# A change to a kernel

A Trainium2 kernel in Tile. Each change is traced through the code before it is run; then its result is given, and at the end why.

## The inputs

From the reference program:

~~~python
D_MODEL = 1024
BATCH = 1
SEQ = 256
DEPTH = 2
HEAD_DIM = 64
N_HEADS_DIFF = 4
N_HEADS_FOX = 4
N_HEADS_SB = 4
N_HEADS_DSA = 4
N_IDX_HEADS = 8
IDX_DIM = 64
TOPK_MAX = 256
ROPE_THETA = 500000.0
ROPE_DIM = HEAD_DIM // 4
Q_BLOCK = 128
D_FF = 2816
N_BRANCH = 4
NORM_EPS = 1e-6
SUBLN_EPS = 1e-5
W_DIFF = N_HEADS_DIFF * 2 * HEAD_DIM
W_FOX = N_HEADS_FOX * HEAD_DIM
W_SB = N_HEADS_SB * HEAD_DIM
W_DSA = N_HEADS_DSA * HEAD_DIM
IN_SPLITS = (
    W_DIFF, W_DIFF, W_DIFF,
    W_FOX, W_FOX, W_FOX, N_HEADS_FOX,
    W_SB, W_SB, W_SB,
    W_DSA, W_DSA, W_DSA, N_IDX_HEADS * IDX_DIM, IDX_DIM, N_IDX_HEADS,
)
IN_WIDTH = sum(IN_SPLITS)
DEPTH_2 = 1
CTX_LEN = 256
GRID_W = 64
H_A = 4
DK_A = 128
DV_A = 128
C_A = H_A * DV_A
SHORT_CONV = 5
CHUNK = 64
H_B = 8
N_B = 64
C_B = H_B * N_B
LORA_W = 64
LORA_A = 64
LORA_G = 128
A_COLS = 4 * C_A + 4 * H_A
B_COLS = 3 * C_B + 2 * LORA_W + 2 * LORA_A + LORA_G
IN_COLS = A_COLS + B_COLS + 2 * D_MODEL
N_GROUPS = 4
TOP_K = 2
def setup_inputs(seed=0):
    out = dict(first_inputs(seed))
    for name, value in second_inputs(seed + 1).items():
        if name != "x":
            out[name + "_2"] = value
    return out
def setup_inputs(seed=0):
    import zlib
    import numpy as np
    out = dict(_drawn_inputs(seed))
    spreads = {}
    factors = {'ffn1_norm': 3.379,
     'mix_norm': 2.924,
     'lam_q2': 7.79,
     'lam_k2': 3.192,
     'diff_gain': 5.582,
     'b_gate': 8.0,
     'ffn2_norm': 4.225,
     'ada_b_2': 5.162,
     'norm_mix_g_2': 3.646,
     'gdn_a_log_2': 3.123,
     'gdn_onorm_g_2': 7.61,
     'rwkv_w2_2': 6.528,
     'rwkv_a0_2': 8.0,
     'rwkv_k_k_2': 35.024,
     'rwkv_k_a_2': 4.048,
     'rwkv_lnx_g_2': 64.0,
     'rwkv_lnx_b_2': 64.0,
     'router_grp_b_2': 200.0,
     'router_exp_b_2': 56.832,
     'c_ctx_2': 4.399,
     'norm_ffn_g_2': 8.0,
     'router_grp_2': 4.484,
     'router_exp_2': 4.494,
     'moe_w_gate_2': 4.345,
     'moe_w_up_2': 4.003,
     'moe_w_down_2': 4.021}
    for name, (base, spread) in spreads.items():
        noise = np.random.default_rng([zlib.crc32(name.encode()), seed]).standard_normal(out[name].shape)
        drawn = base * np.exp(spread * noise) if base else spread * noise
        out[name] = __import__('jax').numpy.asarray(drawn.astype(out[name].dtype))
    for name, factor in factors.items():
        out[name] = (out[name] * factor).astype(out[name].dtype)
    return out
~~~

## The kernel

This version passes the check below. Parts that the changes do not touch are left out, as marked.

~~~python
import math
from contextlib import ExitStack, contextmanager, nullcontext
import concourse.bass as bass
import concourse.tile as tile
from concourse import mybir
F32 = mybir.dt.float32
F32R = mybir.dt.float32r
I32 = mybir.dt.int32
AF = mybir.ActivationFunctionType
OP = mybir.AluOpType
AX = mybir.AxisListType
PSUM = bass.MemoryType.PSUM
P = 128
# ... lines 14 to 19 left out
        self.pool, self.raw, self.nraw, self.part, self.npart = pool, raw, nraw, part, npart
class Core:
    def __init__(self, ctx, tc):
        self.tc = tc
        self.nc = nc = tc.nc
# ... lines 25 to 31 stand in the diff
        nc.vector.memset(self.ones, 1.0)
        self.ident = c.tile([P, P], F32, name="ident")
        nc.gpsimd.affine_select(self.ident, self.ones, pattern=[[1, P]], base=0, channel_multiplier=-1,
                                compare_op=OP.is_equal, fill=0.0)
        self.mhalf = c.tile([P, 1], F32, name="mhalf")
        nc.vector.memset(self.mhalf, -0.5)
    def pool(self, name, side="left", bufs=1):
        return self.tc.tile_pool(name=name, bufs=bufs, side=side, reuse_waits="tile")
    @contextmanager
    def use(self, W=None, **banks):
        was = self.W, self.banks
        self.W, self.banks = W or self.W, dict(self.banks, **banks)
        yield
        self.W, self.banks = was
# ... lines 46 to 51 stand in the diff
        for s in shape[1:]:
            n *= s
        assert n <= W.raw
        t = W.pool.tile([P, n], F32, tag="raw", name="raw", bufs=W.nraw, padded_shape=[P, W.raw])
        v = t
        if len(shape) == 3:
            v = t.rearrange("p (a b) -> p a b", a=shape[1])
        elif len(shape) == 4:
            v = t.rearrange("p (a b c) -> p a b c", a=shape[1], b=shape[2])
        self.nc.sync.dma_start(out=v, in_=src)
        return v
    def split_w(self, view):
        nc, W = self.nc, self.W
        shape = list(view.shape)
        h = W.pool.tile(shape, F32R, tag="wh", name="wh", bufs=W.npart)
        l = W.pool.tile(shape, F32R, tag="wl", name="wl", bufs=W.npart)
        nc.scalar.activation(h, view, AF.Copy)
# ... lines 69 to 75 left out
    def rstd(self, pool, ss, n, eps, name):
        nc = self.nc
        shape = list(ss.shape)
        v = pool.tile(shape, F32, tag=name + "v", name=name + "v")
        nc.vector.tensor_scalar(v, ss, 1.0 / n, eps, op0=OP.mult, op1=OP.add)
        r = pool.tile(shape, F32, tag=name, name=name)
        nc.gpsimd.tensor_tensor(r, v, self.mhalf.to_broadcast(shape), op=OP.pow)
        return r
    def mask(self, pool, name, keep, fill, step, op):
        m = pool.tile([P, P], F32, name=name)
        self.nc.vector.memset(m, keep)
        self.nc.gpsimd.affine_select(m, m, pattern=[[step, P]], base=0, channel_multiplier=-step,
                                     compare_op=op, fill=fill)
# ... lines 89 to 92 left out
    def split(self, h, l, src, eng=None):
        nc = self.nc
        return (nc.scalar.activation(h, src, AF.Copy),
                nc.vector.tensor_tensor(l, src, h.bitcast(F32), op=OP.subtract))
    @contextmanager
    def behind(self, *ins):
        with ExitStack() as s:
# ... lines 100 to 105 stand in the diff
            s = pool.tile([P, 512], F32, tag="sq", name="sq", bufs=1) if sq is None else sq[q]
            self.nc.scalar.activation(s, vs[q], AF.Square, scale=1.0 / 32, accum_out=ss[:, q:q + 1])
        return ss
    def pow(self, pool, v, name):
# ... lines 110 to 117 left out
    def norm_pair(self, pool, x, rs, A, B=None, keep=None, save=None):
        nc = self.nc
        keep = keep or self.np
        hh = keep.tile([P, KC, T], F32R, tag="hh", name="hh")
        hl = keep.tile([P, KC, T], F32R, tag="hl", name="hl")
        for t in range(2):
            ts = slice(t * P, t * P + P)
            xn = [pool.tile([P, 512], F32, tag="xn", name="xn", bufs=4) for _ in range(2)]
# ... lines 126 to 128 left out
            for j in range(2):
                js = slice(4 * j, 4 * j + 4)
                if B is None:
# ... lines 132 to 138 left out
            if save is not None:
# ... lines 140 to 145 left out
    def gates(self, pool, b, h, w_gate, bias, ths=None):
        out = []
        for d in range(0, KC, 2):
            if d % 4 == 0:
                th = pool.tile([P, 4, T], F32, tag="th", name="th", bufs=3) if ths is None else ths[d // 4]
# ... lines 151 to 157 left out
            for j in range(2):
                bb = 0.0 if bias is None else bias[:, b * KC + d + j:b * KC + d + j + 1]
                self.nc.scalar.activation(th[:, d % 4 + j], pg[:, j], AF.Tanh, scale=0.5, bias=bb)
        return out
    def branch(self, y, w_br, th, merged, first):
        nc = self.nc
        kc = y[0].shape[1]
        nd = 16 // kc
        for blk in range(KC // nd):
            wb = self.raw(w_br[:, blk * nd * P:(blk + 1) * nd * P].rearrange("(c p) f -> p c f", p=P), [P, kc, nd * P])
            for half in range(2):
                ws = self.split_w(wb[:, :, half * nd * 64:(half + 1) * nd * 64])
                for i in range(nd // 2):
# ... lines 171 to 176 left out
                    if d % 2 == 1:
                        m = merged[:, d - 1:d + 1]
                        t = th[d // 4][:, (d - 1) % 4:(d - 1) % 4 + 2]
                        if first:
                            nc.vector.scalar_tensor_tensor(m, t, 1.0, pb, op0=OP.add, op1=OP.mult)
                        else:
# ... lines 183 to 189 stand in the diff
            for t in range(2):
                ts = slice(t * P, t * P + P)
                with self.behind(*([last] if c2 == 3 and t == 1 else [])):
                    for ci in range(2):
                        c = 2 * c2 + ci
                        for hf in range(2):
                            hs = slice(hf * 512, hf * 512 + 512)
                            last = self.mm3(acc[t][hf], (m[0][:, c, ts], m[1][:, c, ts]),
                                            (ws[ci][0][:, hs], ws[ci][1][:, hs]), c == 0, c == KC - 1)
        return acc
class Rows:
    def __init__(self, k):
        self.k, self.items, self.at = k, [], {}
    def add(self, name, ap, n):
        self.items.append((name, ap, n // P))
    def place(self):
        pos = 0
        for name, _, n in self.items:
# ... lines 208 to 233 left out
class Block1:
    NF = 22
    SPL = dict(aq=0, ak=512, av=1024, bq=1536, bk=1792, bv=2048, bf=2304, cq=2308, ck=2564, cv=2820,
# ... lines 237 to 246 left out
        self.g = self.cp.tile([P, 2, 512], F32, name="gain", tag="gain")
        self.k.nc.sync.dma_start(out=self.g.rearrange("p a b -> p (a b)"), in_=bcast_rows(self.a[name][l], D))
    def norm_T(self, *ahead):
        k = self.k
        with k.tc.tile_pool(name="nt", bufs=1, reuse_waits="tile") as p, k.use(s=k.banks["g"]):
# ... lines 252 to 256 left out
    def add_x(self, acc, f):
        nc = self.k.nc
        for t in range(2):
            for h in range(2):
                xs = self.x[:, t, h * 512:(h + 1) * 512]
                nc.vector.scalar_tensor_tensor(xs, acc[t][h], f, xs, op0=OP.mult, op1=OP.add)
    def ffn(self, ahead_gain, w_gu, w_down, beside=None, after=None):
        k, nc = self.k, self.k.nc
        with k.tc.tile_pool(name="ffn", bufs=2, reuse_waits="tile") as fp:
            wx = Weights(fp, 2048, 2, 0, 0)
            F = w_down.shape[0]
# ... lines 268 to 271 left out
                return wr, k.raw(w_down[f2 * 256:(f2 + 1) * 256].rearrange("(c p) d -> p c d", p=P), [P, 2, D], wx)
            ahead = loads(0)
            h = self.norm_T(*ahead_gain)
            ins, ins0 = k.norm_ins, k.norm_ins0
# ... lines 276 to 282 stand in the diff
                    ts = slice(t * P, t * P + P)
                    with k.behind(*([i] if t == 1 and len(fs) > 1 else [])):
                        for (f, uh, ul, _), w in zip(fs, ws):
                            for hf in range(2):
                                hs = slice(hf * 512, hf * 512 + 512)
                                i = k.mm3(acc[t][hf], (uh[:, ts], ul[:, ts]), (w[0][:, hs], w[1][:, hs]),
                                          f == 0, f == nf - 1)
            def first(wr):
                ph = [k.ps("g", [P, 2, 256], "ph") for _ in range(2)]
                parts = [(q, c4) for q in range(2) for c4 in range(2)]
                for grp in (parts[:3], parts[3:]):
                    ws = []
                    for q, c4 in grp:
                        with k.behind(*(ins0 if (q, c4) != (0, 0) else [])):
# ... lines 297 to 304 left out
                us = [[fp.tile([P, T], F32R, tag=tag, name=tag, bufs=3) for tag in ("uh", "ul")] for _ in range(2)]
# ... lines 306 to 320 left out
            for f2 in range(1, nf // 2):
                wr, wd = loads(f2)
                for fi in range(2):
# ... lines 324 to 333 left out
                    nc.scalar.activation(uh, sg, AF.Copy)
# ... lines 335 to 340 left out
            self.add_x(acc, 0.5)
            if after is not None:
                with k.behind(*ins):
# ... lines 344 to 346 left out
class Mixer(Block1):
    def setup(self):
# ... lines 349 to 352 left out
        with k.tc.tile_pool(name="mset", bufs=1, reuse_waits="tile") as p:
# ... lines 354 to 374 left out
            nc.scalar.activation(n, ang, AF.Abs)
# ... lines 376 to 379 left out
            for l in range(L):
# ... lines 381 to 388 left out
                nc.scalar.activation(e, e, AF.Exp)
# ... lines 390 to 402 left out
        for b in (0, HD):
            nc.gpsimd.affine_select(self.sel[b:b + HD], self.sel[b:b + HD], pattern=[[1, 4], [0, P]], base=0,
                                    channel_multiplier=-1, compare_op=OP.is_equal, fill=0.0)
# ... lines 406 to 410 left out
    def proj_tok(self, h, w, start, n, tag="tk", bufs=4, ahead=2):
        k, nc = self.k, self.k.nc
        acc = [k.ps("g", [P, 512], "acc") for _ in range(2)]
        wr = None
        for c0 in range(0, KC, ahead):
            ws = {}
            for c in range(c0, min(c0 + ahead, KC), 2):
                if c % 4 == 0:
                    wr = k.raw(w[c * P:(c + 4) * P, start:start + n].rearrange("(c p) f -> p c f", p=P), [P, 4, n])
                with k.behind(*(k.norm_ins0 if ahead > 2 and c else [])):
                    ws[c] = k.split_w(wr[:, c % 4:c % 4 + 2])
            for t in range(2):
                ts = slice(t * P, t * P + P)
                for c in ws:
                    for ci in range(2):
                        k.mm3(acc[t][:, :n], (h[0][:, c + ci, ts], h[1][:, c + ci, ts]), (ws[c][0][:, ci], ws[c][1][:, ci]),
                              c + ci == 0, c + ci == KC - 1)
        o = self.mp.tile([P, 2, n], F32, tag=tag, name="tok", bufs=bufs)
        nc.scalar.activation(o[:, 0], acc[0][:, :n], AF.Copy)
        nc.vector.tensor_copy(o[:, 1], acc[1][:, :n])
        return o
    def proj_feat(self, h, w, start, nch, scale=None):
        k, nc = self.k, self.k.nc
        o = self.mp.tile([P, nch, T], F32, tag="ft", name="feat", bufs=4)
        for f2 in range(nch // 2):
# ... lines 436 to 441 left out
            nc.scalar.activation(o[:, 2 * f2:2 * f2 + 2], pg, AF.Copy)
        return o
    def rope(self, tk, off, nh):
        nc = self.k.nc
        for t in range(2):
# ... lines 447 to 450 left out
            cs = self.cos[:, t].rearrange("p a b -> p (a b)").unsqueeze(1).to_broadcast([P, nh, 16])
            nc.gpsimd.tensor_tensor(m1, x, cs, op=OP.mult)
            for s in range(2):
                sn = self.sin[:, t, s].unsqueeze(1).to_broadcast([P, nh, 8])
                nc.gpsimd.tensor_tensor(m2[:, :, 8 * s:8 * s + 8], v[:, :, 8 - 8 * s:16 - 8 * s], sn, op=OP.mult)
            nc.gpsimd.tensor_tensor(x, m1, m2, op=OP.add)
    def to_feat(self, tk, off, n):
# ... lines 458 to 460 left out
        for c2 in range((nch + 1) // 2):
# ... lines 462 to 470 left out
            else:
                nc.scalar.activation(o[:w, 2 * c2:2 * c2 + m], pt[:w, :m], AF.Copy)
        return o
    def logits(self, q, qo, kk, ko, b, t, fox=False, mask=None):
# ... lines 475 to 483 left out
        if mask is None:
            dg = lg[:, :, t * P:nk]
            nc.vector.tensor_tensor(dg, dg, self.cmask.unsqueeze(1).to_broadcast([P, 2, P]), op=OP.add)
        else:
            dg = lg[:, :, :nk]
            nc.vector.tensor_tensor(dg, dg, mask[:, :nk].unsqueeze(1).to_broadcast([P, 2, nk]), op=OP.add)
        return lg
    def softexp(self, lg, t, cq=None):
# ... lines 492 to 495 left out
        if cq is None:
# ... lines 497 to 502 left out
        for i in range(2):
            nc.scalar.activation(pe[:, i, :nk], lg[:, i, :nk], AF.Exp, scale=0.125, bias=mx[:, i:i + 1],
# ... lines 505 to 508 left out
    def transP(self, pn):
# ... lines 510 to 515 left out
        nc.scalar.activation(o, pt, AF.Copy)
# ... lines 517 to 520 left out
    def attn_diff(self, q, kk, v, l):
        k, nc, ap_ = self.k, self.k.nc, self.ap_
        py = [k.ps("a", [P, 4, P], "py") for _ in range(2)]
        for h2 in range(2):
# ... lines 525 to 535 left out
            for i in range(2):
# ... lines 537 to 539 left out
                nc.tensor.matmul(py[0][:, h], pT[:, 0:P], v[:, 0, vs], start=True, stop=True)
                nc.tensor.matmul(py[1][:, h], pT[:, P:2 * P], v[:, 0, vs], start=True, stop=False)
                nc.tensor.matmul(py[1][:, h], pT[:, 2 * P:], v[:, 1, vs], start=False, stop=True)
# ... lines 543 to 545 left out
        for t in range(2):
            nc.scalar.activation(y[:, t], py[t], AF.Copy)
# ... lines 548 to 550 left out
        for t in range(2):
            nc.gpsimd.tensor_tensor(y[:, t], y[:, t], r[:, t].unsqueeze(2).to_broadcast([P, 4, P]), op=OP.mult)
        yh, yl = self.y_pair(4)
        g = self.dgain[:, l:l + 1]
        for h2 in range(2):
# ... lines 556 to 559 left out
            nc.scalar.activation(yh[:, 2 * h2:2 * h2 + 2], pt, AF.Copy, scale=g)
# ... lines 561 to 563 left out
    def pv_pair(self, pTs, v, off, yh, yl, pr):
        k, nc = self.k, self.k.nc
        py = k.ps("s", [P, T], "pyv")
        for i in range(2):
            h = 2 * pr + i
            vs = slice(off + h * HD, off + (h + 1) * HD)
            o = py[i * HD:(i + 1) * HD]
            nc.tensor.matmul(o, v[:, 0, vs], pTs[i][:, 0:T], start=True, stop=False)
            nc.tensor.matmul(o[:, P:], v[:, 1, vs], pTs[i][:, T:], start=False, stop=True)
        nc.scalar.activation(yh[:, pr], py, AF.Copy)
        nc.vector.tensor_tensor(yl[:, pr], py, yh[:, pr].bitcast(F32), op=OP.subtract)
    def attn_soft(self, q, qo, kk, ko, v, voff, cq=None, masks=None):
# ... lines 576 to 578 left out
        for t in range(2):
            nk = (t + 1) * P
            lgs = [self.logits(q, qo, kk, ko, b, t, cq is not None, None if masks is None else masks[t])
                   for b in (0, HD)]
            for j, lg in enumerate(lgs):
                pe, r = self.softexp(lg, t, None if cq is None else cq[:, t, j::2])
# ... lines 585 to 589 left out
            self.pv_pair(pTs, v, voff, yh, yl, pr)
        return yh, yl
    def fox_cum(self, bv, l):
        k, nc, ap_ = self.k, self.k.nc, self.ap_
# ... lines 594 to 602 stand in the diff
        nc.tensor.matmul(pc[:, 1], k.ones, f[:, 0], start=True, stop=False)
        nc.tensor.matmul(pc[:, 1], k.m_ge, f[:, 1], start=False, stop=True)
        cq = ap_.tile([P, 2, 4], F32, tag="cq", name="cq", bufs=1)
        nc.vector.tensor_copy(cq, pc)
        pt = k.ps("s", [4, T], "ptc")
        for t in range(2):
            nc.tensor.transpose(pt[:, t * P:(t + 1) * P], cq[:, t], k.ident)
        for b in (0, HD):
            nc.vector.tensor_copy(self.ck[b:b + 4], pt)
        return cq
# ... lines 613 to 618 stand in the diff
                b = i * HD
                z = k.ps("a", [P, 384], "z")
# ... lines 621 to 629 stand in the diff
                u = ap_.tile([P, 384], F32, tag="sbu", name="sbu", bufs=2)
                nc.vector.scalar_tensor_tensor(u, z, 0.125, w, op0=OP.mult, op1=OP.subtract)
                for o in (0, T):
                    nc.gpsimd.tensor_tensor(w[:, o:o + P], w[:, o:o + P], k.m_gt, op=OP.mult)
                s = k.ps("s", [P, 384], "sbs")
                nc.tensor.matmul(s[:, 0:T], self.m_lt, w[:, 0:T], start=True, stop=False)
                nc.tensor.matmul(s[:, P:T], k.ones, w[:, T:], start=False, stop=True)
# ... lines 637 to 639 left out
                nc.scalar.activation(al, u, AF.Exp)
# ... lines 641 to 645 left out
    def dsa_masks(self, iq, ik, iw):
        k, nc, ap_ = self.k, self.k.nc, self.ap_
        out = []
        for t in range(2):
# ... lines 650 to 670 left out
            for _ in range(8):
# ... lines 672 to 678 left out
    def mixer(self, l):
# ... lines 680 to 682 left out
        with k.tc.tile_pool(name="mix", bufs=1, reuse_waits="tile") as mp, k.tc.tile_pool(
# ... lines 684 to 730 left out
            acc = k.out_proj(h, a["w_out"][l])
            self.add_x(acc, 0.5)
# ... lines 733 to 739 left out
class Block2:
    def __init__(self, k, a, rows, pool):
# ... lines 742 to 747 left out
        nc.gpsimd.affine_select(self.sel4, k.ones[0:4].unsqueeze(1).to_broadcast([4, 4, P]),
                                pattern=[[1, 4], [0, P]], base=0, channel_multiplier=-1,
                                compare_op=OP.is_equal, fill=0.0)
# ... lines 751 to 756 left out
        for s in (16, 32):
            m = c.tile([P, 64], F32, name="low%d" % s)
            nc.vector.memset(m, 0.0)
            for b in range(0, P, 64):
                n = 32 // s
                v = m[b:b + 64].rearrange("p (n e s) -> p n e s", e=2, s=s)[:, :, 0]
                one = k.ones[b:b + 64, 0:n * s].rearrange("p (n s) -> p n s", s=s)
                nc.gpsimd.affine_select(v, one, pattern=[[-2 * s, n], [0, s]], base=-s, channel_multiplier=1,
                                        compare_op=OP.is_ge, fill=0.0)
                nc.gpsimd.affine_select(v, v, pattern=[[2 * s, n], [0, s]], base=2 * s - 1, channel_multiplier=-1,
                                        compare_op=OP.is_ge, fill=0.0)
            self.low[s] = m
    def inverse(self, U, nb, size):
        k, nc = self.k, self.k.nc
        pool = self.pool
        B = 16
# ... lines 773 to 778 left out
        W = pool.tile([P, B, B], F32, tag="inv", name="Ub", bufs=3)
        nc.vector.tensor_scalar(W, t[:, :, 0:B], self.halves[:, 0:1], None, op0=OP.mult)
        nc.vector.scalar_tensor_tensor(W, t[:, :, B:], self.halves[:, 1:2], W, op0=OP.mult, op1=OP.add)
# ... lines 782 to 785 left out
        for i in range(B - 2, -1, -1):
            n = B - 1 - i
            prv = pr[:, :n * n].rearrange("p (j k) -> p j k", j=n)
            nc.vector.tensor_tensor(prv, W[:, i + 1:, i].unsqueeze(1).to_broadcast([P, n, n]),
# ... lines 790 to 809 left out
        of = lambda t: (lambda q, n: t[q, n])
        gs = [slice(0, m), slice(m, nb)]
        DT, DD = [], []
        for g in gs:
            for out, src in ((DD, Yt), (DT, Yc)):
                dst = pool.tile([P, m, 64], F32, tag="t2", name="D", bufs=self.t2)
                nc.gpsimd.memset(dst, 0.0)
                for b in range(4):
# ... lines 818 to 820 left out
                    if src is Yc:
                        nc.scalar.activation(o, src[bs, g], AF.Copy)
# ... lines 823 to 825 left out
        for s in (16, 32):
            last = s == 32
            low = self.low[s].unsqueeze(1).to_broadcast([P, m, 64])
# ... lines 829 to 854 left out
        for i, g in enumerate(gs):
# ... lines 856 to 859 left out
            nc.scalar.activation(U[lo, g, lo], DT[i][lo], AF.Copy)
            nc.gpsimd.tensor_copy(U[hi, g, hi], DT[i][hi])
        return U
    def gdn_setup(self):
# ... lines 864 to 869 left out
        nc.scalar.activation(self.nA, self.nA, AF.Exp)
        nc.vector.tensor_scalar(self.nA, self.nA, -1.0, None, op0=OP.mult)
    def proj(self, u, w, start, n, evict):
        k = self.k
        W = k.W
        wide = W.raw // KC
        cs = min(KC, W.part // P)
        for f0 in range(0, n, 256):
            pg = k.ps("g", [P, 2, T], "pg")
            for g0 in range(f0, min(f0 + 256, n), wide):
                m = min(wide, n - g0)
                wr = k.raw(w[:, start + g0: start + g0 + m].rearrange("(c p) f -> p c f", p=P), [P, KC, m])
                for h0 in range(0, m, P):
                    mm = min(P, m - h0)
                    fi = (g0 + h0 - f0) // P
# ... lines 885 to 890 left out
    def conv(self, u, w, start, cw):
        k, nc, pool = self.k, self.k.nc, self.pool
        o = self.keep.tile([P, 4, T], F32, tag="cv%d" % start, name="cvo")
        def evict(i, m, pg):
            pad = pool.tile([P, 2, T + 4], F32, tag="t2", name="pad", bufs=self.t2)
            nc.gpsimd.memset(pad, 0.0)
            nc.scalar.activation(pad[:, :, 2:T + 2], pg, AF.Copy)
# ... lines 898 to 913 left out
    def l2n(self, ft, scale, tk, both):
# ... lines 915 to 917 left out
        for t, pt in self.tok_of(ft):
            nc.scalar.activation(tk[:, t], pt, AF.Copy)
# ... lines 920 to 922 left out
        if scale != 1.0:
            nc.vector.tensor_scalar(r, r, scale, None, op0=OP.mult)
        for t in range(2):
            nc.gpsimd.tensor_tensor(tk[:, t], tk[:, t], r[:, t].unsqueeze(2).to_broadcast([P, 4, P]), op=OP.mult)
        ob = pool.tile([P, 4, T], F32, tag="l2b", name="l2b") if both else None
        for h2 in range(2):
# ... lines 929 to 932 left out
            nc.scalar.activation(ft[:, 2 * h2:2 * h2 + 2], pt, AF.Copy)
# ... lines 934 to 936 left out
    def gdn_proj(self, u, w, with_out):
# ... lines 938 to 940 left out
        ab = self.keep.tile([16, 2, T], F32, name="ab")
        def ev_ab(i, m, pg):
            nc.scalar.activation(ab[:, 0], pg[:16, 0], AF.Copy)
            nc.vector.tensor_copy(ab[:, 1], rev(pg[:16, 0]))
# ... lines 945 to 948 left out
        return ab, qc, kc, vc
    def gdn(self, cols, s0, with_out, name, Sout=None):
        k, nc, pool = self.k, self.k.nc, self.pool
        ab, qT, kT, vc = cols
        pab = k.ps("s", [P, 2, 2, 16], "pab")
        for d in range(2):
            for n in range(2):
                nc.tensor.transpose(pab[:, d, n], ab[:, d, n * P:(n + 1) * P], k.ident[:16, :16])
        G = pool.tile([P, 2, 2, 4], F32, tag="G", name="G")
        Be = pool.tile([P, 2, 2, 4], F32, tag="Be", name="Be")
        G2 = pool.tile([P, 2, 2, 4], F32, tag="G2", name="G2")
        for d in range(2):
            nc.vector.tensor_tensor(G[:, d], pab[:, d, :, 4 * d:4 * d + 4],
# ... lines 962 to 970 stand in the diff
            nc.vector.tensor_tensor(G[:, d], G[:, d], self.nA[:, 4 * d:4 * d + 4].unsqueeze(1).to_broadcast([P, 2, 4]),
                                    op=OP.mult)
        rowp = k.ps("s", [4, 4, P], "rowp")
        for dn in range(4):
            nc.tensor.matmul(rowp[:, dn], G[:, dn // 2, dn % 2], k.m_ge, start=True, stop=True)
# ... lines 976 to 988 left out
        nc.scalar.activation(nbe, col, AF.Exp)
# ... lines 990 to 997 left out
        nc.scalar.activation(kds, kds, AF.Exp)
        gt = pool.tile([P, 4, 4], F32, tag="gt", name="gt")
        nc.scalar.activation(gt, pgt, AF.Exp)
        if with_out:
# ... lines 1002 to 1008 left out
            nc.scalar.activation(eg, pcol, AF.Exp)
# ... lines 1010 to 1017 left out
        for n in range(2):
            nc.gpsimd.tensor_tensor(kd[:, n], ktok[:, n], kds[:, n].unsqueeze(2).to_broadcast([P, 4, P]), op=OP.mult)
        for n, pt in self.tok_of(kTb):
            nc.vector.tensor_tensor(kd[:, 2 + n], pt, kds[:, 2 + n].unsqueeze(2).to_broadcast([P, 4, P]), op=OP.mult)
        nc.vector.tensor_copy(vcb, rev(vc))
        bv = pool.tile([P, 4, 4, P], F32, tag="bv", name="bv")
        for d in range(2):
            for n, pt in self.tok_of((vc, vcb)[d]):
                nc.vector.tensor_tensor(bv[:, 2 * d + n], pt, Be[:, d, n].unsqueeze(2).to_broadcast([P, 4, P]),
# ... lines 1027 to 1030 left out
        b4 = lambda ap: ap.unsqueeze(1).to_broadcast([P, 4, P])
        def factors(h):
# ... lines 1033 to 1041 left out
            nc.scalar.activation(E, E, AF.Exp)
# ... lines 1043 to 1062 left out
        for h in range(4):
            this = factors(h)
            if last is not None:
# ... lines 1066 to 1070 left out
        S = s0
        vn = bv
        Ss = []
        for n in range(2):
# ... lines 1075 to 1077 left out
            for d in range(2):
                dn = 2 * d + n
                r = bv[:, dn]
                if S is not None:
# ... lines 1082 to 1091 left out
                nc.scalar.activation(vn[:, dn], pv, AF.Copy)
# ... lines 1093 to 1097 left out
                if S is None:
# ... lines 1099 to 1106 left out
        h4 = lambda ap: ap.unsqueeze(2).to_broadcast([P, 4, P])
# ... lines 1108 to 1136 left out
class Rwkv(Block2):
    HB = 64
    MU = dict(r=0, k=4, v=8, w=12, a=13, g=14)
    def rwkv_setup(self):
# ... lines 1141 to 1147 left out
        nc.gpsimd.affine_select(self.sel8, k.ones[0:8, 0:64].unsqueeze(1).to_broadcast([8, 8, 64]),
# ... lines 1149 to 1194 left out
    def rwkv_proj(self, u, w, with_out, colmajor):
        keep = self.keep
# ... lines 1197 to 1414 left out
class Tail(Rwkv):
# ... lines 1416 to 1425 left out
    def ada(self, pool, units, s, dst):
        k, nc = self.k, self.k.nc
        w = self.a["ada_w_2"][0]
        ab = self.R["ada_b_2"]
        for u in units:
# ... lines 1431 to 1433 left out
            acc = pool.tile([P, 512], F32, tag="ada", name="adacc", bufs=2)
# ... lines 1435 to 1444 left out
    def row(self, pool, m, dst, scale=1.0):
# ... lines 1446 to 1479 left out
    def rwkv_out(self, y, bon, cols, ob):
        k, nc, pool, a = self.k, self.k.nc, self.pool, self.a
        vT, _, lo, _ = cols
# ... lines 1483 to 1489 left out
        nc.scalar.activation(sg, sg, AF.Tanh, scale=0.5)
# ... lines 1491 to 1493 left out
        b8 = lambda ap: ap.unsqueeze(2).to_broadcast([P, 8, 64])
# ... lines 1495 to 1513 left out
        for p in range(4):
# ... lines 1515 to 1519 left out
            nc.scalar.activation(o(ob[:, p]), v, AF.Copy)
    def first_max(self, pool, x, n, name):
        nc = self.k.nc
        bc = lambda ap: ap.unsqueeze(2).to_broadcast([P, 2, n])
        iota = self.riota[:, 8 - n:8].unsqueeze(1).to_broadcast([P, 2, n])
# ... lines 1525 to 1534 left out
    def moe_early(self, pool):
# ... lines 1536 to 1544 left out
        nc.scalar.activation(self.cntm[:, 0], self.k.m_gt, AF.Copy)
        nc.scalar.activation(self.cntm[:, 1], self.k.ones, AF.Copy)
# ... lines 1547 to 1549 left out
        A, B = self.modulation(2, self.mT, self.R["norm_ffn_g_2"], 3, 4)
# ... lines 1551 to 1553 left out
    def route(self, pool, t):
        k, nc = self.k, self.k.nc
        ps = k.ps("a", [P, 2, 36], "prt")
# ... lines 1557 to 1560 left out
        nc.vector.tensor_tensor(lg, ps, self.rb.unsqueeze(1).to_broadcast([P, 2, 36]), op=OP.add)
        sel, gm = self.first_max(pool, lg[:, :, 0:4], 4, "g")
        slot = pool.tile([P, 2], F32, name="slot")
# ... lines 1564 to 1572 left out
        nc.vector.tensor_reduce(slot, tmp, axis=AX.X, op=OP.add)
# ... lines 1574 to 1577 left out
        return sel, slot, cnti, (lg, gm)
    def expert_weights(self, pool, lg, gm, sel):
        nc = self.k.nc
        ge = pool.tile([P, 2, 4], F32, name="gexp")
        nc.vector.tensor_tensor(ge, lg[:, :, 0:4], gm.unsqueeze(2).to_broadcast([P, 2, 4]), op=OP.subtract)
        nc.scalar.activation(ge, ge, AF.Exp)
# ... lines 1584 to 1588 left out
        for i in range(2):
            nc.vector.tensor_tensor(el[:, i], lg[:, i, 4:36].rearrange("p (g e) -> p g e", g=4),
                                    sel[:, i].unsqueeze(2).to_broadcast([P, 4, 8]), op=OP.mult)
# ... lines 1592 to 1597 left out
        nc.scalar.activation(e2, e2, AF.Exp)
# ... lines 1599 to 1603 left out
        b8 = lambda ap: ap.unsqueeze(2).to_broadcast([P, 2, 8])
# ... lines 1605 to 1608 left out
    def moe_gather(self, pool, base, xs, sel, slot):
# ... lines 1610 to 1622 left out
        for c in range(KC):
            for x in range(2):
# ... lines 1625 to 1628 left out
                if x == 0:
                    nc.scalar.activation(ts[x][:, c], pg, AF.Copy)
# ... lines 1631 to 1633 left out
    def moe_pass(self, pool, base, tok, wx, x, weights):
# ... lines 1635 to 1641 left out
        def prepare():
# ... lines 1643 to 1647 left out
            for g2 in range(2):
# ... lines 1649 to 1652 left out
                nc.scalar.activation(oT[:, 2 * g2:2 * g2 + 2], pt, AF.Copy)
        def down(g, e, acc, hh, hl, wd):
            for f in range(2):
                w = k.split_w(wd[:, f])
                for hf in range(2):
                    hs = slice(hf * 512, hf * 512 + 512)
                    k.mm3(acc[hf], (hh[:, f], hl[:, f]), (w[0][:, hs], w[1][:, hs]),
                          e == 0 and f == 0, e == NE - 1 and f == 1)
        def scatter(g, acc):
            og = pool.tile([P, 2, 2, 512], F32R, name="og", tag="og")
            for hf in range(2):
                m = pool.tile([P, 512], F32, name="ogm", tag="ogm", bufs=2)
                nc.vector.tensor_tensor(m, acc[hf], self.mrows[2][:, hf], op=OP.mult)
                k.split(og[:, 0, hf], og[:, 1, hf], m)
            for i in range(2):
                for hf in range(2):
# ... lines 1669 to 1675 stand in the diff
            for e in range(NE):
                raws = []
                for s, shape in ((a["moe_w_gate_2"], [P, KC, FE]), (a["moe_w_up_2"], [P, KC, FE]),
                                 (a["moe_w_down_2"], [P, 2, D])):
                    raws.append(k.raw(s[0, g, e].rearrange("(c p) f -> p c f", p=P), shape, weights[n % len(weights)]))
# ... lines 1681 to 1688 left out
                if last is None:
# ... lines 1690 to 1695 left out
                if last is not None:
# ... lines 1697 to 1702 left out
                nc.scalar.activation(hh, pt, AF.Copy)
                nc.vector.tensor_tensor(hl, pt, hh.bitcast(F32), op=OP.subtract)
                last = (g, e, acc, hh, hl, raws[2])
            was = acc
        down(*last)
        scatter(NG - 1, acc)
        for i in range(2):
            for hf in range(2):
                o = x[:, i, hf * 512:hf * 512 + 512]
                nc.vector.tensor_tensor(o, o, py[i][hf], op=OP.add)
# ... lines 1713 to 1715 left out
    def ada_ctx(self):
        k = self.k
        self.ada_setup()
        with k.pool("ad", "right") as ap, k.use(W=Weights(ap, 1024, 6, 0, 0)):
            self.ada(ap, range(4), 1, self.mC)
# ... lines 1721 to 1727 stand in the diff
                    cx = xp.tile([P, 2, D], F32, name="ctx")
                    nc.sync.dma_start(out=cx, in_=a["ctx_2"][0].rearrange("(t p) d -> p t d", p=P))
                    m = xp.tile([P, KC, T], F32, name="ctxT")
                    for t in range(2):
                        r = k.rms(xp, cx, t, 1e-6)
                        nc.vector.tensor_scalar(cx[:, t], cx[:, t], r, None, op0=OP.mult)
                        for j in range(2):
# ... lines 1735 to 1737 left out
                            nc.scalar.activation(m[:, 4 * j:4 * j + 4, t * P:t * P + P], pt, AF.Copy)
                    A, B = self.modulation(0, self.mC, R["norm_mix_g_2"], 0, 1)
# ... lines 1740 to 1743 left out
                with k.pool("gcp", "right") as self.pool, k.use(W=Weights(self.pool, 2048, 2, 1024, 2)):
# ... lines 1745 to 1747 left out
                    for c in cols:
                        d = None
                        if c is not None:
                            d = self.dram.tile(list(c.shape), F32, name="c" + c.name)
                            nc.sync.dma_start(out=d, in_=c)
                        self.ctx.append(d)
    def ctx_load(self, cols):
        out = []
        for i, d in enumerate(cols):
            t = None
            if d is not None:
                t = self.keep.tile(list(d.shape), F32, name="cl%d" % i)
                self.k.nc.sync.dma_start(out=t, in_=d)
            out.append(t)
# ... lines 1762 to 1768 stand in the diff
            with k.pool("rcl", "right") as self.keep, k.pool("rc", "right") as self.pool:
                self.t2 = 6
                self.rwkv(self.ctx_load(self.ctx[4:]), None, False, "rc", Sout=self.Sb)
    def ada_rest(self, units):
        k = self.k
        with k.pool("cx", "right") as xp, k.use(W=Weights(xp, 2048, 3, 0, 0)):
            self.ada(xp, units, 0, self.mT)
    def begin(self, x, pool):
# ... lines 1777 to 1780 left out
        with k.pool("lx", "right") as xp:
# ... lines 1782 to 1784 left out
            A, B = self.modulation(1, self.mT, R["norm_mix_g_2"], 0, 1)
# ... lines 1786 to 1805 left out
    def load_u(self, pool, src, u=None):
        k = self.k
        if u is None:
# ... lines 1809 to 1812 left out
    def mix(self, start):
        k, a = self.k, self.a
        w = a["w_in_2"][0]
        with ExitStack() as right, ExitStack() as left:
            gk = self.gk = right.enter_context(k.pool("gk", "right"))
            proj = ExitStack()
            up = proj.enter_context(k.pool("up", "right"))
            wp = Weights(proj.enter_context(k.pool("uw", "right")), 2048, 2, 1024, 3)
            u = start(up)
# ... lines 1822 to 1828 stand in the diff
                self.keep, self.pool, self.t2 = rk, rp, 8
                cols = self.rwkv_proj(u, w, True, True)
                y = rk.tile([P, 2, 512], F32, name="yrw")
                bon = rk.tile([P, 2, 8], F32, name="bon")
                self.rwkv(cols, self.Sb, True, "rl", None, y, bon)
                self.rwkv_out(y, bon, cols, ob)
                with k.use(**G), k.pool("gp", "right") as self.pool:
                    self.keep, self.t2 = gk, 2
                    self.gdn_z(u, w, oa)
                    gcols = self.gdn_proj(u, w, True)
            proj.close()
            with k.use(**G), k.pool("gm", "right") as self.pool:
                self.t2 = 6
                self.gdn_out(self.gdn(gcols, self.Sa, True, "gl"), oa)
        return oa, ob
    def finish(self, oa, ob, out):
        k = self.k
        with k.pool("mw", "right") as wp, k.pool("mt", "right") as self.tp, k.pool("mo", "right") as op, k.pool("x2", "right") as xp, k.pool(
                "mr", "right") as self.early, k.use(W=Weights(wp, 2048, self.nmid, 1024, 3)):
# ... lines 1848 to 1850 left out
            self.moe(x, out, op)
    def merge(self, oa, ob, x, op):
        k, nc, a = self.k, self.k.nc, self.a
        wide = lambda v: v.rearrange("p a b -> p (a b)")
# ... lines 1855 to 1861 stand in the diff
        nc.sync.dma_start(out=x, in_=self.x1)
        fg = self.early.tile([P, 2, 512], F32, name="fg", tag="m2")
        nc.sync.dma_start(out=wide(fg), in_=bcast_ap(a["final_norm"], D))
        for t in range(2):
# ... lines 1866 to 1876 left out
        acc = k.out_proj(u, a["w_out_2"][0])
        for t in range(2):
            for q in range(2):
                xs = x[:, t, q * 512:q * 512 + 512]
                tmp = op.tile([P, 512], F32, tag="ogm", name="ytmp", bufs=2)
                nc.vector.tensor_tensor(tmp, acc[t][q], rows[:, q], op=OP.mult)
                nc.vector.tensor_tensor(xs, xs, tmp, op=OP.add)
    def moe(self, x, out, op):
        k, nc, a = self.k, self.k.nc, self.a
        early = Weights(self.early, 2048, self.nearly, 0, 0)
        with k.pool("moe") as mp:
            xmd = self.dram.tile([P, 2, D], F32, name="xmd")
            with k.pool("mx") as xp:
# ... lines 1890 to 1892 left out
                for i in range(2):
# ... lines 1894 to 1897 left out
                    for j in range(2):
# ... lines 1899 to 1904 left out
                        if j == 0:
                            nc.scalar.activation(o, pt, AF.Copy)
# ... lines 1907 to 1914 left out
            with k.pool("ml") as lp:
                late = Weights(lp, 2048, self.nlate, 0, 0)
                weights = [early] * self.nearly + [k.W] * self.nmid + [late] * self.nlate
# ... lines 1918 to 1926 left out
                for i in range(2):
                    r = k.rms(mp, x, i, 1e-6, "f", [op.tile([P, 512], F32, tag="ogm", name="fsq", bufs=2) for _ in range(2)])
# ... lines 1929 to 1932 left out
def network(tc, out, a):
    with ExitStack() as ctx:
        k = Core(ctx, tc)
        k.masks()
        L = a["w_in"].shape[0]
        rows = k.rows = Rows(k)
        for n in ("c_ctx_2", "c_2", "ada_b_2", "norm_mix_g_2", "norm_ffn_g_2",
# ... lines 1940 to 1942 left out
            for s in a[n].shape:
# ... lines 1944 to 1950 left out
        k.W = Weights(first.enter_context(k.pool("wp")), 2048, 3, 1024, 3)
# ... lines 1952 to 1955 left out
        with k.pool("rt", "right") as rp:
# ... lines 1957 to 1961 left out
        def beside():
            tail.ada_ctx()
            with k.pool("rt", "right") as rp:
# ... lines 1965 to 1987 left out
_OUTS = [((1, 256, 1024), "float32")]
def kernel(**inputs):
# ... lines 1990 to 1994 left out
    for name in _INS:
        v = np.ascontiguousarray(inputs[name])
        arrays["in_%s_dram" % name] = v
        args[name] = nc.dram_tensor("in_%s_dram" % name, v.shape, mybir.dt.from_np(v.dtype), kind="ExternalInput").ap()
    shape, dtype = _OUTS[0]
    out = nc.dram_tensor("out_0_dram", shape, mybir.dt.from_np(np.dtype(dtype)), kind="ExternalOutput").ap()
# ... lines 2001 to 2004 left out
~~~

## The check

Each version is built for the chip and then run in the instruction-level simulator with its race detector on. The run must end, and the outputs must be finite and agree with the reference within bounds. A version can fail by a data race, a semaphore race, a deadlock, NaN or inf, wrong values, a read of memory that it has not written, or a refusal by the build. The simulator fills memory that was never written with NaN and refuses most reads of bytes that still belong to an earlier tile. Tile gives a tile its slot at its first write; tiles of one tag take their slots in the order in which the code first writes them, while other ready work may be reordered; a deadlock over slots is found when the kernel is built. The race detector takes semaphore waits and drains, with what follows from them, as order. Queue order serves between TensorE's matmuls and transposes, except in the row-tile case below; on another engine it does not order a compute instruction's write after an earlier compute instruction's read, whatever the distance. It also counts as data races, when nothing orders them, two engines on one PSUM bank and 32-partition quadrant, reads included; two matmuls from different row tiles of one tiling mode into one bank and quadrant; and two Pool instructions in which different Q7 cores both read or both write the same 16 partitions, the cores being counted from each operand's start partition. A wait on an engine's compute instruction covers its earlier compute instructions. Most reads of SBUF or PSUM bytes last written under another tensor's name are refused, padding included.

## Change 1, to the kernel above

~~~diff
--- before.py
+++ after.py
@@ -25,7 +25,8 @@
         self.ctx = ctx
         self.const = ctx.enter_context(tc.tile_pool(name="const", bufs=1))
         self.psum = ctx.enter_context(tc.tile_pool(name="ps", bufs=1, space=PSUM))
-        self.banks = dict(a=("a", 4), g=("g", 2), s=("s", 2))
+        self.banks = dict(a=("a", 3), w=("w", 1), g=("g", 2), s=("s", 2))
+        self.fill = None
         self.W = None
         c = self.const
         self.ones = c.tile([P, P], F32, name="ones")
@@ -46,6 +47,14 @@
     def ps(self, kind, shape, name):
         tag, bufs = self.banks[kind]
         return self.psum.tile(shape, F32, tag=tag, name=name, bufs=bufs)
+    def ps4(self, name):
+        return [[self.ps("aaaw"[2 * t + q], [P, 512], name) for q in range(2)] for t in range(2)]
+    def warm(self, ins, n=1):
+        if self.fill is not None:
+            with self.behind(ins):
+                for _ in range(n):
+                    self.nc.tensor.matmul(self.ps("w", [P, 4, P], "warm"), self.fill,
+                                          self.fill.unsqueeze(1).to_broadcast([P, 4, P]), start=True, stop=True)
     def raw(self, src, shape, W=None):
         W = W or self.W
         n = 1
@@ -100,6 +109,14 @@
             for i in ins:
                 s.enter_context(self.tc.issue_after(i.ins))
             yield
+    def ln_set(self):
+        return self.nc.scalar.preload_act_table_set("natural_log_exp_and_others")
+    def log1p_exp(self, e, scale, pre):
+        nc = self.nc
+        with self.behind(pre):
+            x = nc.scalar.activation(e, e, AF.Exp, scale=scale)
+            with self.behind(x):
+                nc.scalar.activation(e, e, AF.Ln, bias=1.0)
     def sumsq(self, pool, vs, name, sq=None):
         ss = pool.tile([P, 2], F32, tag=name, name=name, bufs=2)
         for q in range(2):
@@ -183,7 +200,7 @@
                             nc.vector.scalar_tensor_tensor(t, t, 1.0, pb, op0=OP.add, op1=OP.mult)
                             nc.gpsimd.tensor_tensor(m, m, t, op=OP.add)
     def out_proj(self, m, w):
-        acc = [[self.ps("a", [P, 512], "acc") for _ in range(2)] for _ in range(2)]
+        acc = self.ps4("acc")
         for c2 in range(4):
             wr = self.raw(w[c2 * 256:(c2 + 1) * 256].rearrange("(c p) d -> p c d", p=P), [P, 2, D])
             ws = [self.split_w(wr[:, ci]) for ci in range(2)]
@@ -276,7 +293,7 @@
             if beside is not None:
                 with k.behind(*ins):
                     beside()
-            acc = [[k.ps("a", [P, 512], "acc") for _ in range(2)] for _ in range(2)]
+            acc = k.ps4("acc")
             def down(*fs):
                 ws = [k.split_w(f[3]) for f in fs]
                 for t in range(2):
@@ -594,9 +611,8 @@
         f = ap_.tile([P, 2, 4], F32, tag="ff", name="ff", bufs=1)
         e = ap_.tile([P, 2, 4], F32, tag="fe", name="fe", bufs=1)
         nc.vector.tensor_tensor(f, bv[:, :, 256:260], self.bfgt[:, l].unsqueeze(1).to_broadcast([P, 2, 4]), op=OP.add)
-        nc.scalar.activation(e, f, AF.Abs)
-        nc.scalar.activation(e, e, AF.Exp, scale=-1.0)
-        nc.scalar.activation(e, e, AF.Ln, bias=1.0)
+        with k.behind(nc.scalar.activation(e, f, AF.Abs)):
+            k.log1p_exp(e, -1.0, k.ln_set())
         nc.vector.scalar_tensor_tensor(f, f, 0.0, e, op0=OP.min, op1=OP.subtract)
         pc = k.ps("s", [P, 2, 4], "pc")
         nc.tensor.matmul(pc[:, 0], k.m_ge, f[:, 0], start=True, stop=True)
@@ -613,6 +629,7 @@
     def attn_sb(self, ft, v, voff):
         k, nc, ap_ = self.k, self.k.nc, self.ap_
         yh, yl = self.y_pair(2)
+        pre = None
         for pr in range(2):
             als = []
             for i in range(2):
@@ -621,9 +638,11 @@
                 nc.tensor.matmul(z[:, 0:T], ft[b:b + HD, 2 + pr, 0:P], ft[b:b + HD, pr, :], start=True, stop=True)
                 nc.tensor.matmul(z[:, T:], ft[b:b + HD, 2 + pr, P:T], ft[b:b + HD, pr, P:T], start=True, stop=True)
                 e = ap_.tile([P, 384], F32, tag="sbe", name="sbe", bufs=2)
-                nc.scalar.activation(e, z, AF.Abs)
-                nc.scalar.activation(e, e, AF.Exp, scale=-0.125)
-                nc.scalar.activation(e, e, AF.Ln, bias=1.0)
+                ab = nc.scalar.activation(e, z, AF.Abs)
+                if pre is None:
+                    with k.behind(ab):
+                        pre = k.ln_set()
+                k.log1p_exp(e, -0.125, pre)
                 w = ap_.tile([P, 384], F32, tag="sbw", name="sbw", bufs=2)
                 nc.vector.tensor_scalar(w, z, 0.125, 0.0, op0=OP.mult, op1=OP.max)
                 nc.gpsimd.tensor_tensor(w, w, e, op=OP.add)
@@ -962,9 +981,8 @@
                                     self.dtb[:, 4 * d:4 * d + 4].unsqueeze(1).to_broadcast([P, 2, 4]), op=OP.add)
             nc.scalar.activation(Be[:, d], pab[:, d, :, 8 + 4 * d:12 + 4 * d], AF.Tanh, scale=0.5)
         nc.vector.tensor_scalar(Be, Be, 0.5, 0.5, op0=OP.mult, op1=OP.add)
-        nc.scalar.activation(G2, G, AF.Abs)
-        nc.scalar.activation(G2, G2, AF.Exp, scale=-1.0)
-        nc.scalar.activation(G2, G2, AF.Ln, bias=1.0)
+        with k.behind(nc.scalar.activation(G2, G, AF.Abs)):
+            k.log1p_exp(G2, -1.0, k.ln_set())
         nc.vector.scalar_tensor_tensor(G.rearrange("p a b c -> p (a b c)"), G.rearrange("p a b c -> p (a b c)"), 0.0,
                                        G2.rearrange("p a b c -> p (a b c)"), op0=OP.max, op1=OP.add)
         for d in range(2):
@@ -1669,7 +1687,7 @@
                     for q in range(2):
                         nc.tensor.matmul(py[i][hf], oT[:, g, i], og[:, q, hf], start=g == 0 and q == 0,
                                          stop=g == NG - 1 and q == 1)
-        py = [[k.ps("a", [P, 512], "py") for _ in range(2)] for _ in range(2)]
+        py = k.ps4("py")
         last, n = None, 0
         for g in range(NG):
             acc = [k.ps("g", [P, 512], "acc") for _ in range(2)]
@@ -1721,7 +1739,7 @@
     def ctx_first(self):
         k, nc, a, R = self.k, self.k.nc, self.a, self.R
         self.gdn_setup()
-        with k.use(g=("s", 2)), k.pool("gck", "right") as self.keep:
+        with k.use(g=k.banks["s"]), k.pool("gck", "right") as self.keep:
             with k.pool("gcu", "right") as up:
                 u = [up.tile([P, KC, T], F32R, name="cu%d" % i) for i in range(2)]
                 with k.pool("cx", "right") as xp:
@@ -1762,7 +1780,7 @@
         return out
     def ctx_second(self):
         k = self.k
-        with k.use(g=("s", 2)):
+        with k.use(g=k.banks["s"]):
             with k.pool("gcl", "right") as self.keep, k.pool("gc", "right") as self.pool:
                 self.t2 = 6
                 self.gdn(self.ctx_load(self.ctx[:4]), None, False, "gc", Sout=self.Sa)
@@ -1822,7 +1840,10 @@
             lu = self.lat.enter_context(k.pool("lu"))
             oa = lu.tile([P, 4, T], F32, name="oa")
             ob = lu.tile([P, 4, T], F32, name="ob")
-            G = dict(a=("a", 4), g=("a", 4), s=("a", 4))
+            k.fill = lu.tile([P, P], F32R, name="fill")
+            k.nc.scalar.activation(k.fill, k.ones, AF.Copy)
+            G = k.banks["a"]
+            G = dict(a=G, g=G, s=G)
             rk = left.enter_context(k.pool("rk"))
             rp = left.enter_context(k.pool("rp"))
             with k.use(W=wp):
@@ -1855,7 +1876,7 @@
         u = self.tp.tile([P, 2, KC, T], F32R, name="u", tag="gt1")
         u = self.load_u(None, self.u_lat, [u[:, i] for i in range(2)])
         th = self.tp.tile([P, 4, 4, T], F32, name="ths", tag="gt0")
-        with k.use(g=("a", 4)):
+        with k.use(g=k.banks["a"]):
             ths = [k.gates(None, b, u, a["w_in_2"][0][:, 3984:6032], None, [th[:, 2 * b + i] for i in range(2)])
                    for b in range(2)]
         merged = op.tile([P, KC, T], F32, name="merged2", tag="og")
~~~

### Trace

1. The hunks in order.
- Hunk 1: PSUM tag "a" drops from 4 to 3 bufs, a new tag "w" has 1, and `self.fill = None` is added.
- Hunk 2: adds `ps4` and `warm`.
- Hunk 3: adds `ln_set` and `log1p_exp`.
- Hunks 4 and 5: `out_proj` and `ffn` take `ps4("acc")`.
- Hunks 6, 7, 8 and 9: `fox_cum`, `attn_sb` and `gdn` do Abs, a table preload, Exp and Ln.
- Hunk 10: `moe_pass` takes `ps4("py")`.
- Hunks 11 and 12: `ctx_first` and `ctx_second` alias g to `k.banks["s"]`.
- Hunk 13: `mix` adds the tile `fill` to pool "lu" and aliases a, g and s to `k.banks["a"]`.
- Hunk 14: `merge` aliases g to `k.banks["a"]`.

2. Bank total. The old tags held 4 + 2 + 2 = 8 slots; the new ones hold 3 + 1 + 2 + 2 = 8. PSUM is padded to a bank per tile and the Trainium skill gives 8 banks of 2 KiB per partition, so the pool exactly fills it. `[P, 512]` fp32 is 2048 bytes, one bank.

3. `ps4`: `"aaaw"[2 * t + q]` gives (0,0)=a, (0,1)=a, (1,0)=a, (1,1)=w. That is four distinct banks, indexed `acc[t][q]` as before. `dict(self.banks, **banks)` keeps the key "w" through every `use`, so the lookup never misses. With "a" alone a four-tile set would not fit in three slots; the printed four-tile sites, `out_proj`, `ffn` and `moe_pass`, are all converted.

4. Can two `ps4` sets be alive together and starve "w"? In `ffn`, `acc` is first written after `beside()` and read out by `self.add_x(acc, 0.5)` before the `after` branch. In the mixer, `acc = k.out_proj(h, a["w_out"][l])` is followed by `add_x`. In `merge`, `out_proj` is consumed by the loop with `tmp` before `moe`. In `moe_pass`, `py` is consumed by the last loop. Each later first write of "w" waits for readers that do not depend on it. No cycle follows.

5. Does some printed place need four "a" slots at once outside `ps4`?
- `attn_sb`: one `z` per trip, last read by `scalar_tensor_tensor(u, z, ...)`. Trip 0 uses slot 0, trip 1 slot 1, trip 2 slot 2, trip 3 slot 0 after trip 0's `u`. No reader of trip 0's `z` depends on trip 3.
- `attn_diff`: two `py` tiles stay open across heads, leaving one slot where two were left. Whether `logits` draws on "a" is in left-out lines; a one-at-a-time use would still run in one slot.
- `route`: one `prt`, read by `tensor_tensor(lg, ps, ...)`.
- `ffn`: `ph` uses "g".
- `moe_pass`: the old `py` already held all of "a", so nothing between its first write and last read could use that tag; the same code now meets three held slots.

6. `G` in `mix`: a, g and s share three slots where they shared four. In printed `gdn` code, `pab` is read into G and Be, then `rowp` is written by four matmuls. `proj` holds one `pg` per f0, evicted before the next. In `conv` the evict reads `pg` into `pad`. `tok_of` yields `pt` one at a time and its readers follow in the loop body. Printed lines show at most two tiles that need one another at a time. In `ctx_first` g and s already share two slots and run `gdn` there, which supports small lifetimes for those kinds, but any use of kind "a" inside `factors` and `inverse` is in left-out lines. The count there is not formed.

7. `merge`: `gates` allocates `pg` of kind "g" in tag "a" and reads it with Tanh activations for j = 0 and 1. It finishes each pair before needing another; three slots suffice. The out_proj accumulators come later.

8. `ctx_first` and `ctx_second`: `k.banks["s"]` is `("s", 2)` unless inside another `use`. `norm_T` swaps s only inside its own `with`, and `beside()` runs after `self.norm_T(*ahead_gain)` returned, so `use` has restored the banks. The value equals the old literal there. In `mix`, the plain `k.banks["a"]` is read before `k.use(**G)`, so it is `("a", 3)`, matching the tag's bufs.

9. The table preload. Could an Exp or Ln run under the wrong table, giving a smooth wrong result as the Trainium skill warns? The named set holds both exp and ln. Other ACT work may be scheduled between the preload and the Exp, Tanh from `gdn` for instance. The skill states that a pass of the compiler back end puts a load before every activation that needs one, so an intervening switch is repaired and the preload is a placement choice. In `attn_sb` a single `pre` covers four trips, and `nc.scalar.activation(al, u, AF.Exp)` belongs to the same set.

10. Order in `log1p_exp`. In `fox_cum`, the `with` expression traces Abs first; then `k.ln_set()` is evaluated inside the block, so the preload follows Abs, Exp follows both, and Ln follows Exp. In `attn_sb` the first trip traces Abs, preload, Exp, Ln; trips 1 to 3 trace Abs, Exp, Ln with edges to the old `pre`. Every edge points to an earlier-traced instruction, so no cycle arises from the edges alone.

11. Exp reads `e`, which Abs wrote on the same engine, and Ln reads Exp's output in place. Queue order does not cover that, and the added edges are NoSync. The RAW dependency is still tracked from tile access history: `issue_after` adds an edge and removes none. Whether the builder could fold a data edge into a NoSync edge between the same two instructions is not shown; the documented wording is additive. The values match: Abs, then exp(scale·|x|), then ln(1+e), with scales -1.0, -0.125 and -1.0 as before.

12. `fill`: `lu.tile([P, P], F32R)`, 512 bytes per partition, written by `activation(k.fill, k.ones, AF.Copy)`. `ones` is memset in `Core.__init__`. An F32R output of a Copy is the form `split` uses. No printed hunk calls `warm`, and unchanged lines cannot call a name that did not exist, so neither its matmuls nor the read of `fill` ever execute. The growth is 512 bytes; the pool totals are in left-out lines, so no sum is formed. A later stale `k.fill` reference is harmless without a caller.

13. Return types: `behind` uses `i.ins`. Activations and matmuls already serve through it (`split` returns an activation and a `tensor_tensor`, `last` is a matmul result). `preload_act_table_set` is assumed to exist and to return the same sort of object; nothing printed contradicts this.

14. Weighing. No fault is met on printed lines. The residual risks are a hidden place needing four "a" slots (a build-time deadlock, most likely in `gdn` or `inverse` under `G`) and the same-engine edges in step 11. The riskiest access is Ln's in-place read of `e` behind Exp; it is closed by access-history tracking of `nc.scalar.activation(e, e, AF.Ln, bias=1.0)`. For the banks, `"aaaw"[2 * t + q]` closes the four-tile sets. The forecast is a pass, with deadlock as the leading alternative.

Verdict before the run: it passes the check (chance of passing: 73 in 100).

### Result

The version passed the check.

## Why change 1 passed

A near version deadlocked:

~~~text
DeadlockException: Deadlock detected!
Tile gain_6252 (needed by I-6253, InstDMACopy from kernel.py::265) is waiting for a slot of tag 'gain' (without tag= or offset=, a tile's tag is its name) of pool 'x' (bufs=1); all of that tag's slots are held by gain_3109.
Tile lg_4933 (needed by I-4934, InstMatmult from kernel.py::496) is waiting for a slot of tag 'a0' of pool 'ps' (bufs=1); all of that tag's slots are held by py_4820.
Tile lg_4937 (needed by I-4938, InstMatmult from kernel.py::496) is waiting for a slot of tag 'a1' of pool 'ps' (bufs=1); all of that tag's slots are held by py_4821.
[cut]
~~~

From that version to this one (the hunks that bear on the fault; 5 others are left out):

~~~diff
--- before.py
+++ after.py
@@ -26,6 +26,6 @@
         self.const = ctx.enter_context(tc.tile_pool(name="const", bufs=1))
         self.psum = ctx.enter_context(tc.tile_pool(name="ps", bufs=1, space=PSUM))
-        self.banks = dict(a=("a0", "a1", "a2", "a3"), g=("g0", "g1"), s=("s0", "s1"))
-        self.turn = {}
+        self.banks = dict(a=("a", 3), w=("w", 1), g=("g", 2), s=("s", 2))
+        self.fill = None
         self.W = None
         c = self.const
@@ -46,10 +46,10 @@
         self.W, self.banks = was
     def ps(self, kind, shape, name):
-        tags = self.banks[kind]
-        n = self.turn.get(tags, 0)
-        self.turn[tags] = n + 1
-        return self.psum.tile(shape, F32, tag=tags[n % len(tags)], name=name, bufs=1)
+        tag, bufs = self.banks[kind]
+        return self.psum.tile(shape, F32, tag=tag, name=name, bufs=bufs)
+    def ps4(self, name):
+        return [[self.ps("aaaw"[2 * t + q], [P, 512], name) for q in range(2)] for t in range(2)]
     def warm(self, ins, n=1):
-        if "w" in self.banks:
+        if self.fill is not None:
             with self.behind(ins):
                 for _ in range(n):
~~~

The place that the message points to is `attn_diff`. Its two `py` tiles, drawn with `k.ps("a", [P, 4, P], "py")`, are written head by head and are read out by `nc.scalar.activation(y[:, t], py[t], AF.Copy)` after the loop, so two "a" slots stay held while later heads still need logits.

Here all "a" tiles share one tag, `a=("a", 3)`, taken by `tag, bufs = self.banks[kind]`. A logits tile takes whichever slot is free: the third one, again and again, without waiting for `py`.

The near version gave each bank its own tag with `bufs=1` and chose by `tags[n % len(tags)]`. The message shows `py_4820` holding 'a0' and `py_4821` holding 'a1', while `lg_4933` and `lg_4937` wait for exactly those. Likely earlier logits had taken 'a2' and 'a3' and the turn came round. `py` cannot be released until later heads run, and those need the logits: a cycle, though the near version had four banks and this one gives "a" three. The wait on 'gain' is likely only downstream.

The deciding rule comes from the message: a first write waits for a slot of its own tag.

On a chip. No chip run of this version is shown, and a pass in the simulator leaves that open.

The trace in hindsight. The forecast was right. Step 5 decided it: it saw that `py` stays open across heads, "leaving one slot where two were left". It rested on left-out lines for whether `logits` uses "a"; the message settles that it does, since lg tiles wait on 'a0' and 'a1' in the near version. Step 6 has one slip: it says that `gdn` runs in `ctx_first`, but the printed call `self.gdn(self.ctx_load(self.ctx[:4]), None, False, "gc", Sout=self.Sa)` stands in `ctx_second`, where g and s share the same two slots, so its argument holds there. Step 6 left the count under `G` open and step 13 assumed that `preload_act_table_set` exists; the pass settles both for the build and simulator. The deadlock over "a" slots that step 14 kept as an alternative is absent here, though it placed it most likely in `gdn` or `inverse`, while the near version's lay in `attn_diff`. The Ln read of step 11 also passed.

To carry over. When PSUM slots are cut or split into tags, find the tiles held across a loop and check that the tiles made inside it can get a slot of their own tag that is not held; one tag with several bufs and a fixed rotation over single-slot tags differ there.
